# A change to a kernel

A Trainium2 kernel in Tile. Each change is traced through the code before it is run; then its result is given, and at the end why.

## The inputs

From the reference program:

~~~python
D_MODEL = 4096
BATCH = 1
SEQ = 256
DEPTH = 1
N_BRANCHES = 2
POOL_WIDTH = D_MODEL // 2
CONV_WIDTH = D_MODEL // 2
POOL_WINDOWS = (2, 4, 8, 16)
N_POOL_GROUPS = len(POOL_WINDOWS)
POOL_GROUP_DIM = POOL_WIDTH // N_POOL_GROUPS
CONV_K = 3
NORM_EPS = 1e-6
SPLIT_SIZES = (POOL_WIDTH, POOL_WIDTH, CONV_WIDTH, CONV_WIDTH, CONV_WIDTH, CONV_WIDTH,
               N_BRANCHES * D_MODEL)
PROJ_WIDTH = sum(SPLIT_SIZES)
SPLIT_POINTS = tuple(int(v) for v in np.cumsum(SPLIT_SIZES)[:-1])
kernel_name = "hybrid_pool_shortconv_gated_merge"
_drawn_inputs = setup_inputs
def setup_inputs(seed: int = 0) -> dict:
    key = jax.random.key(seed)
    ks = jax.random.split(key, 11)
    d = D_MODEL
    x = jax.random.normal(ks[0], (BATCH, SEQ, d), jnp.float32)
    norm_w = 1.0 + 0.02 * jax.random.normal(ks[1], (DEPTH, d), jnp.float32)
    w_in = jax.random.normal(ks[2], (DEPTH, d, PROJ_WIDTH), jnp.float32) * d ** -0.5
    pool_w = jax.random.normal(ks[3], (DEPTH, N_POOL_GROUPS, POOL_GROUP_DIM, POOL_GROUP_DIM), jnp.float32) * POOL_GROUP_DIM ** -0.5
    pool_scale = 1.0 + 0.1 * jax.random.normal(ks[4], (DEPTH, POOL_WIDTH), jnp.float32)
    conv_w = jax.random.normal(ks[5], (DEPTH, CONV_K, CONV_WIDTH), jnp.float32) * CONV_K ** -0.5
    conv_b = 0.02 * jax.random.normal(ks[6], (DEPTH, CONV_WIDTH), jnp.float32)
    gate_b = 0.02 * jax.random.normal(ks[7], (DEPTH, N_BRANCHES, d), jnp.float32)
    w_branch = jax.random.normal(ks[8], (DEPTH, N_BRANCHES, POOL_WIDTH, d), jnp.float32) * POOL_WIDTH ** -0.5
    w_out = jax.random.normal(ks[9], (DEPTH, d, d), jnp.float32) * d ** -0.5
    final_norm_w = 1.0 + 0.02 * jax.random.normal(ks[10], (d,), jnp.float32)
    return {"x": x, "norm_w": norm_w, "w_in": w_in, "pool_w": pool_w,
            "pool_scale": pool_scale, "conv_w": conv_w, "conv_b": conv_b,
            "gate_b": gate_b, "w_branch": w_branch, "w_out": w_out,
            "final_norm_w": final_norm_w}
def setup_inputs(seed=0):
    import zlib
    import numpy as np
    out = dict(_drawn_inputs(seed))
    spreads = {}
    factors = {'norm_w': 3.857, 'conv_b': 40.237, 'gate_b': 8.0, 'final_norm_w': 8.125, 'pool_scale': 8.0}
    for name, (base, spread) in spreads.items():
        noise = np.random.default_rng([zlib.crc32(name.encode()), seed]).standard_normal(out[name].shape)
        drawn = base * np.exp(spread * noise) if base else spread * noise
        out[name] = __import__('jax').numpy.asarray(drawn.astype(out[name].dtype))
    for name, factor in factors.items():
        out[name] = (out[name] * factor).astype(out[name].dtype)
    return out
~~~

## The kernel

This version passes the check below. Parts that the changes do not touch are left out, as marked.

~~~python
from collections import deque
from contextlib import ExitStack
import concourse.bass as bass
import concourse.tile as tile
from concourse import mybir
from concourse._compat import with_exitstack
from concourse.masks import make_identity
F32 = mybir.dt.float32
F32R = mybir.dt.float32r
BF16 = mybir.dt.bfloat16
AF = mybir.ActivationFunctionType
ALU = mybir.AluOpType
P = 128
T = 256
D = 4096
HALF = D // 2
NU = 1024
NH = 512
EPS = 1e-6
WINDOWS = (2, 4, 8, 16)
KB = 256
ND, NS, NB = 8, 6, 2
CELLS = 15
NRAW = 3
AHEAD = 4
TICK = 6
WARM = 18
TAIL = 3
SIX5 = "PPPPPSPSPSPSPSPS"
FIRST = (0, 1, 8, 2, 9, 3, 10, 11, 4, 12, 13, 5, 14, 6, 15, 7)
OPENED = 12
SIX4 = "PPPPSPSPSPSPSPSP"
SEVEN3 = "PPPSPSPSPSPSPSPS"
EIGHT3 = "PPPSPSPSSPSPSSPS"
EIGHT = "PSPSPSPSPSPSPSPS"
NINE = "PSPSPSPSSPSPSSPS"
NINE_A = "PSPSSPSPSSPSPSPS"
NINE_B = "PSPSPSPSSPSSPSPS"
HOST = "PPPBPPMMPSPSSPSSPSS"
OUT3 = "PSPSPSPSPSPSSPPP"
B0 = "PPPPSSPS"
B1 = "PSPSPSPP"
@with_exitstack
def hybrid_block(ctx: ExitStack, tc: tile.TileContext, x, xc, prm, rows_in, w_in, pool_w, w_branch, w_out, out):
    nc = tc.nc
    xf, of = x[0], out[0]
    gate_b, final_w = rows_in[0:2], rows_in[2]
    pin = tc.keep_in_program_order
    def act(dst, src, func=AF.Copy, **kw):
        return pin(nc.scalar.activation(dst, src, func, **kw))
    def tt(dst, a, b, op):
        return pin(nc.vector.tensor_tensor(out=dst, in0=a, in1=b, op=op))
    def mul(dst, a, b):
        return tt(dst, a, b, ALU.mult)
    def add(dst, a, b):
        return tt(dst, a, b, ALU.add)
    def sub(dst, a, b):
        return tt(dst, a, b, ALU.subtract)
    def stt(dst, a, s, b, op0, op1, **kw):
        return pin(nc.vector.scalar_tensor_tensor(out=dst, in0=a, scalar=s, in1=b, op0=op0, op1=op1, **kw))
    def load(dst, src):
        return pin(nc.sync.dma_start(dst, src))
    def feed(dst, src):
        return pin(nc.scalar.dma_start(dst, src))
    def move(dst, src):
        return pin(nc.gpsimd.dma_start(dst, src))
    def gather(dst, src):
        return pin(nc.gpsimd.dma_start(dst, src, accum_op=ALU.add))
    const = ctx.enter_context(tc.tile_pool(name="const", bufs=1))
    PSUM = bass.MemoryType.PSUM
    psum = ctx.enter_context(tc.tile_pool(name="psum", bufs=1, space=PSUM))
    dram = ctx.enter_context(tc.tile_pool(name="dram", bufs=1, space=bass.MemoryType.DRAM))
    def sb(name, shape, dt=F32):
        return const.tile(shape, dt, name=name)
    arena = sb("arena", [P, (4 * ND + 7 * NS + 8 * (NB - 1)) * KB], F32R)
    ring = sb("ring", [P, CELLS, 2, NH], F32R)
    raw = sb("raw", [P, NRAW, 2 * NU])
    E = sb("E", [P, 2, NU])
    Y = sb("Y", [P, 2, NU])
    sa = sb("sa", [P, 8, P])
    ident = sb("ident", [P, P])
    par = sb("par", [P, 112])
    rin = sb("rin", [P, 3])
    rout = sb("rout", [P, 2])
    ssq = sb("ssq", [P, 2, 4])
    ossq = sb("ossq", [P, 2, 5])
    PE_ = [[psum.tile([P, NH], F32, name=f"sums{t}{n}") for n in range(2)] for t in range(2)]
    PF = [psum.tile([P, NH], F32, name=f"shared{i}") for i in range(4)]
    gates_d = dram.tile([2, 4, P, 2, NU], F32, name="gates_d")
    g_d = dram.tile([2, P, 2, NU], F32, name="g_d")
    y_d = dram.tile([2, 2, P, 4, 2, T], F32, name="y_d")
    m_d = dram.tile([4, P, 4, 2, T], F32, name="m_d")
    o_d = dram.tile([3, P, 2, NU], F32, name="o_d")
    t_d = dram.tile([P, 2, 4, P], F32R, name="t_d")
    xrows = xf.rearrange("(t p) d -> p t d", p=P)
    def norm_col(j):
        return par[:, j:j + 1]
    def tap_col(n, b):
        return par[:, 32 + 16 * n + b:33 + 16 * n + b]
    def bias_col(b):
        return par[:, 80 + b:81 + b]
    def scale_col(b):
        return par[:, 96 + b:97 + b]
    opening = ExitStack()
    ctx.enter_context(opening)
    op = opening.enter_context(tc.tile_pool(name="opening", bufs=1))
    extra = op.tile([P, NS, 2, P], F32R, name="extra")
    bands_open = ExitStack()
    ctx.enter_context(bands_open)
    band_pool = {}
    Q3, Q5, Q6, Q7, A12, A22, A11, A21 = range(8)
    LAST = ("s", NS + NB - 1)
    side = {}
    last_pair = {}
    def open_last(dt):
        stack = ExitStack()
        ctx.enter_context(stack)
        pool = stack.enter_context(tc.tile_pool(name="last", bufs=1, side="right"))
        last_pair.update(stack=stack, tile=pool.tile([P, 8 * KB], dt, name="last_pair"))
    open_last(F32R)
    def place(region):
        kind, i = region
        if kind == "p":
            return 4 * KB * i, 4
        if kind == "y":
            return i[0] * KB, i[1]
        if i < NS:
            return (4 * ND + 7 * i) * KB, 7
        return (4 * ND + 7 * NS + 8 * (i - NS)) * KB, 8
    class Operand:
        def __init__(self, kind, region):
            self.o, room = place(region)
            n = 4 if kind == "P" else room
            self.kind, self.region, self.n = kind, region, n
            self.ready = False
        @property
        def view(self):
            n = self.n
            if self.region == LAST:
                q = last_pair["tile"][:, 0:n * KB]
            else:
                q = arena[:, self.o:self.o + n * KB]
            return q.rearrange("p (a o c) -> p a o c", a=2, o=n)
        def standing(self, k, t):
            i = (0 if self.kind == "P" else 4) + {(1, 0): 0, (1, 1): 1, (0, 0): 2, (0, 1): 3}[k, t]
            if i == self.n:
                e = extra[:, self.region[1]]
                return e[:, 0], e[:, 1]
            return self.view[:, 0, i], self.view[:, 1, i]
        def entry(self, i):
            if self.kind == "P":
                s = side["tile"]
                return (s[:, 0, i], s[:, 1, i]) if i < 4 else (self.view[:, 0, i - 4], self.view[:, 1, i - 4])
            return self.view[:, 0, i], self.view[:, 1, i]
    class Ring:
        def __init__(self):
            self.head, self.live = 0, set()
        def alloc(self, n):
            cells = [(self.head + i) % CELLS for i in range(n)]
            if self.live & set(cells):
                return None
            self.live |= set(cells)
            self.head = (self.head + n) % CELLS
            return cells
        def release(self, cell):
            self.live.remove(cell)
    rg = Ring()
    def runs(cells):
        at = 0
        while at < len(cells):
            n = 1
            while at + n < len(cells) and cells[at + n] == cells[at] + n:
                n += 1
            yield slice(at, at + n), slice(cells[at], cells[at] + n)
            at += n
    def highs(cells, src):
        for i, c in runs(cells):
            act(ring[:, c, 0], src[:, i])
    def lows(cells, src):
        for i, c in runs(cells):
            sub(ring[:, c, 1], src[:, i], ring[:, c, 0].bitcast(F32))
    def high(cell, a=0, b=NH):
        return ring[:, cell, 0, a:b]
    def low(cell, a=0, b=NH):
        return ring[:, cell, 1, a:b]
    def quarters(tile_):
        return tile_.rearrange("p a (b c) -> p (a b) c", c=NH)
    class Step:
        def __init__(self, unit, kind, src=None, op=None, **kw):
            self.unit, self.kind, self.src, self.op = unit, kind, src, op
            self.__dict__.update(kw)
            self.raw = None
            self.prepared = self.halved = False
            self.pre, self.mid = [], []
        def first(self):
            if self.kind == "B":
                return []
            def rounded(cells):
                self.q = self.raw.rearrange("p (i c) -> p i c", i=4)
                self.cells = cells
                if self in steps[:2]:
                    for i in range(4):
                        if self is steps[0] and i == 0:
                            copy(ring[:, cells[0], 0], self.q[:, 0])
                        else:
# ... lines 206 to 209 left out
                else:
                    highs(cells, self.q[:, 0:len(cells)])
            return [(3 if self.kind == "S" else 4, None, rounded)]
        def rest(self):
            if self.kind == "P":
                def rests(_):
                    if self in steps[:2]:
                        for i in range(4):
                            if self is steps[0] and i % 2 == 0:
                                x_low(0, 1 - i // 2)
                            lows(self.cells[i:i + 1], self.q[:, i:i + 1])
                    elif self.halved:
                        for i in (0, 2):
                            lows(self.cells[i:i + 2], self.q[:, i:i + 2])
                    else:
                        lows(self.cells, self.q)
                return [(None, None, rests)] + self.mid
            if self.kind == "S":
                def added(_):
                    q = self.q
                    add(sums[:, 0:2], q[:, 3:4].to_broadcast([P, 2, NH]), q[:, 1:3])
                    lows(self.cells[2:3], q[:, 2:3])
                    add(sums[:, 2], sums[:, 0], q[:, 2])
                    lows(self.cells[0:2], q[:, 0:2])
                    add(sums[:, 3], sums[:, 2], q[:, 0])
                def split(cells):
                    self.sum_cells = cells
                    highs(cells[0:2], sums[:, 0:2])
                    for i in (2, 3):
                        highs(cells[i:i + 1], sums[:, i:i + 1])
                    lows(cells[0:2], sums[:, 0:2])
                    lows(cells[2:4], sums[:, 2:4])
                return [(None, None, added)] + self.mid + [(4, None, split)]
            if self.kind == "B":
                def parts(cells):
                    self.cells = cells
                    highs(cells, quarters(E))
                    lows(cells, quarters(E))
                return [(4, lambda: self.unit.flags.get("base"), parts)]
            def pooled(cells):
                self.pool_cells = cells
                q = quarters(E)[:, 2 * self.g:2 * self.g + 2]
                highs(cells, q)
                lows(cells, q)
            return [(None, None, lambda _: lows(self.cells, self.q)),
                    (2, lambda: self.unit.flags.get(f"pooled{self.g}"), pooled)]
        def groups(self):
            gs = []
            if self is steps[0]:
                for k in (1, 0):
                    for n in (1, 0):
                        cell = self.cells[2 * (1 - k) + 1 - n]
                        h, l = high(cell), low(cell)
                        for i in range(3):
                            for t in range(2):
                                ah, al = self.op.standing(k, t)
                                gs.append([("E", t, n), [((ah, h), (al, h), (ah, l))[i]], ()])
                        gs[-1][2] = [cell]
            elif self.kind == "P":
                for k in (1, 0):
                    for n in reversed(self.halves):
                        cell = self.cells[2 * (1 - k) + 1 - n]
                        for t in self.toks:
                            ah, al = self.op.standing(k, t)
                            gs.append([("E", t, n), [(ah, high(cell)), (ah, low(cell)), (al, high(cell))], ()])
                        if self.final:
                            gs[-1][2] = [cell]
            else:
                d, w = self.cells, self.sum_cells
                prods = {"M1": (A11, d[2], ("F", 0, 0)),
                         "N3": (Q3, d[1], ("E", 0, 0)),
                         "M2": (A12, d[0], ("E", 0, 1)),
                         "N5": (Q5, w[1], ("F", 0, 1)),
                         "N7": (Q7, w[0], ("F", 1, 0)),
                         "N6": (Q6, w[2], ("F", 1, 1)),
                         "N4": (A22, w[3], ("E", 1, 1))}
                order = ("M2", "N3", "N4", "M1", "N7", "N5", "N6") if self.closing else (
                    "M2", "N3", "M1", "N7", "N5", "N6", "N4")
                for nm in order:
                    o, cell, bank = prods[nm]
                    ah, al = self.op.entry(o)
                    mm = [(ah, high(cell)), (ah, low(cell)), (al, high(cell))]
                    gs.append([bank, mm, [cell]])
            return gs
    EB = [("E", t, n) for t in range(2) for n in range(2)]
    FB = [("F", t, n) for t in range(2) for n in range(2)]
    class Join:
        slot, prepared = None, False
    class Unit:
        def __init__(self, name, src, seq, ops, epi, scaled=False, before=None, dst=None):
            self.name, self.scaled, self.before, self.epi, self.dst = name, scaled, before, epi, dst or E
            self.flags = {}
            self.urgent, self.lead = None, 2
            self.pending = deque()
            self.join = Join()
            self.cornered = False
            self.steps = []
            for kind, i in seq:
                self.steps.append(Step(self, kind, src(i), ops[i], toks=(0, 1), halves=(0, 1), final=True,
                                       closing=False))
            self.rotates, self.late = True, False
            self.main = list(self.steps)
            self.main[-1].closing = self.main[-1].kind == "S"
            self.s = any(st.kind == "S" for st in self.steps)
            self.total, self.seen = {}, {}
            for st in self.main:
                if st.kind == "P":
                    for b in EB:
                        self.total[b] = self.total.get(b, 0) + 6
                else:
                    for b in FB + EB:
                        if b != ("E", 1, 0):
                            self.total[b] = self.total.get(b, 0) + 3
        def closed(self, banks):
            return all(self.seen.get(b, 0) == self.total.get(b, 0) for b in banks)
    def bank_of(b):
        kind, t, n = b
        return PF[2 * t + n] if kind == "F" else PE_[t][n]
    def shared(i):
        return PF[i]
    def evacuate(u, t, n):
        kw = dict(scale=rin[:, t:t + 1]) if u.scaled and not u.late else {}
        act(u.dst[:, t, n * NH:(n + 1) * NH], PE_[t][n], **kw)
    CORNER = {("F", 1, 1): 0, ("F", 0, 1): 1, ("F", 0, 0): 2, ("F", 1, 0): 3}
    def copy_corners(u):
        while u.pending and u.join.slot is not None:
            b = u.pending.popleft()
            act(u.join.slot[:, CORNER[b]], bank_of(b))
    def corner_sums(u):
        copy_corners(u)
        if u.cornered or u.pending or u.join.slot is None or not u.closed(FB):
            return
        u.cornered = True
        q = u.join.slot
        add(q[:, 0], q[:, 2], q[:, 0])
        add(q[:, 3], q[:, 0], q[:, 3])
        sub(q[:, 0:2], q[:, 1:2].to_broadcast([P, 2, NH]), q[:, 0::3])
    def combine(u):
        d = u.dst
        if u.s:
# ... lines 350 to 352 left out
            d4 = d.rearrange("p t (n c) -> p t n c", n=2)
            if u.late:
                for t in range(2):
                    gather(d4[:, t], q[:, t])
            elif u.scaled:
                for t in range(2):
                    stt(d4[:, t], q[:, t], rin[:, t:t + 1], d4[:, t], ALU.mult, ALU.add)
            else:
                add(d4, d4, q)
            u.join.prepared = True
        u.flags["base"] = True
        hush[0] = now[0] + (HUSH if u.late else 0)
        quiet[0] = now[0] + QUIET
        if u.urgent:
            u.urgent()
    def corners(d):
        def q(t, n):
            return d[:, t, n * NH:(n + 1) * NH]
        act(q(0, 1), shared(0))
        add(q(1, 0), q(0, 1), shared(3))
        add(q(1, 1), q(1, 0), shared(2))
        sub(d[:, :, 0:NH], shared(1).rearrange("p (o n) -> p o n", o=1).to_broadcast([P, 2, NH]),
            d[:, 1].rearrange("p (n c) -> p n c", n=2))
    def transposes(src, done):
        items = []
        for j in range(4):
            def f(j=j):
                for i in range(2):
                    for t in range(2):
                        c = (2 * j + i) * P
                        pin(nc.tensor.transpose(shared(j)[:, i * T + t * P:i * T + (t + 1) * P],
                                                src[:, t, c:c + P], ident))
                done(j)
            items.append(f)
        return items
    def pairs(items):
        return [lambda a=a, b=b: (a(), b()) for a, b in zip(items[::2], items[1::2])]
    def put(dst, src):
        for k in range(2):
            move(dst[:, :, 1 - k], src.rearrange("p (q k) t -> p q k t", k=2)[:, :, k])
    def chan(tile_):
        return tile_.rearrange("p a n -> p (a n)").rearrange("p (b t) -> p b t", t=T)
    def bankview(j):
        return shared(j).rearrange("p (b t) -> p b t", t=T)
    def gap(n):
        return [None] * n
    units = []
    x_regions = [("p", i) for i in range(ND)] + [("s", i) for i in range(NS + NB)]
    def make_ops(kinds):
        return [Operand(k, r) for k, r in kinds]
    x_ops = make_ops([("P" if r[0] == "p" else "S", r) for r in x_regions])
    y_ops = [make_ops([("P", ("y", (41 * n + 4 * i, 4))) for i in range(5)] +
                      [("S", ("y", (i, 7))) for i in ((61, 68, 75) if n else (34, 20, 27))]) for n in range(2)]
    m_ops = make_ops([("P" if r[0] == "p" else "S", r) for r in x_regions])
    def sequence(text, np_, total, both):
        text = [c for c in text if c in "PS"]
        ns = text.count("S")
        assert len(text) == total
        ss = list(range(np_, np_ + ns))
        ps = list(range(np_)) + list(range(np_ + ns, total))
        assert total - np_ - ns <= both
        return [(c, (ss if c == "S" else ps).pop(0)) for c in text]
    def seq_x(text):
        if text is FIRST:
            return [("P", i) for i in FIRST]
        if text.count("S") > NS + NB:
            ps, ss = list(range(ND - 1)), list(range(ND, ND + NS + NB)) + [ND - 1]
            return [(c, (ss if c == "S" else ps).pop(0)) for c in text]
        return sequence(text, ND, ND + NS + NB, NB)
    def seq_y(text):
        return sequence(text, 8 - text.count("S"), 8, 0)
    def in_unit(name, col, epi, text, **kw):
        units.append(Unit(name, lambda i: w_in[col // NU, i], seq_x(text), x_ops, epi, scaled=True, **kw))
        units[-1].text = text
        return units[-1]
    def side_items():
        i = ND - 1
        def scaled():
            for k in range(2):
                v = sa[:, 6 - 2 * k:8 - 2 * k]
                act(v, v, scale=norm_col(2 * i + k))
        move(sa[:, 4:].rearrange("p o c -> p (o c)"), xc[i])
        return [scaled, None, lambda: sums_s(sa)] + gap(3) + [
            lambda: act(side["tile"][:, 0], sa[:, 0:4]), None,
            lambda: sub(side["tile"][:, 1], sa[:, 0:4], side["tile"][:, 0].bitcast(F32)),
            lambda: move(t_d, side["tile"]), lambda: move(side["tile"], t_d)]
    def silu_y(late):
        def silu(t):
            act(Y[:, t], Y[:, t], AF.Silu, **(dict(scale=rin[:, t:t + 1]) if late else {}))
        return gap(18 if late else 3) + [lambda: silu(0), None, lambda: silu(1)]
    def rescale(d):
        return gap(18) + [lambda: act(d[:, 0], d[:, 0], scale=rin[:, 0:1]), None,
                          lambda: act(d[:, 1], d[:, 1], scale=rin[:, 1:2])]
    def conv_units(c, first):
        base = 2 * HALF + c * NU
        def b_epi(u):
            def copy(j):
                act(chan(Y)[:, 2 * j:2 * j + 2], bankview(j))
            return gap(6) + transposes(E, copy) + [lambda: move(g_d[c], Y)]
        def c_epi(u):
            def copy(j):
                if j == 3:
                    for i in range(4):
                        act(chan(E)[:, 2 * i:2 * i + 2], bankview(i))
            def taps(j):
                v, y = chan(E)[:, 2 * j:2 * j + 2], chan(Y)
                for i in range(2):
                    b = 2 * j + i
                    kb = 8 * c + b
                    act(y[:, b], v[:, i], AF.Identity, scale=tap_col(2, kb), bias=bias_col(kb))
                for s in (1, 2):
                    for i in range(2):
                        b = 2 * j + i
                        kb = 8 * c + b
                        stt(y[:, b, s:], v[:, i, 0:T - s], tap_col(2 - s, kb), y[:, b, s:], ALU.mult, ALU.add)
            items = gap(6) + pairs(transposes(E, copy)) + gap(1)
            for j, n in enumerate((1, 7, 8, 8)):
                items += gap(n) + [lambda j=j: taps(j)]
            return items + [lambda: move(E, g_d[c])] + gap(6) + [lambda: mul(E, E, Y), lambda: put(y_d[1, c], chan(E))]
        u = in_unit(f"cz{c}", base + 3 * HALF, lambda u: silu_y(u.late) + (gap(4) + side_items() if first else []),
                    FIRST if first else SIX4, dst=Y)
        u.rotates, u.late = first, not first
        in_unit(f"cb{c}", base + HALF, b_epi, NINE_B if c else NINE_A).urgent = lambda: mul(E, E, Y)
        u = in_unit(f"cu{c}", base, lambda u: rescale(Y), EIGHT3, dst=Y)
        u.late, u.rotates = True, False
        in_unit(f"cc{c}", base + 2 * HALF, c_epi, NINE_A).urgent = lambda: mul(E, E, Y)
    def pool_units(c):
        u = in_unit(f"pz{c}", HALF + c * NU, lambda u: silu_y(True) + gap(4) + band_items(c), HOST if c else SIX4, dst=Y)
        u.late, u.rotates = True, False
        in_unit(f"pu{c}", c * NU, lambda u: [], EIGHT).urgent = lambda: None
    def band_items(c):
        if c == 0:
            side["stack"].close()
            pool = bands_open.enter_context(tc.tile_pool(name="bands", bufs=1))
            band_pool.update(cnt=pool.tile([P, 2], F32, name="cnt"),
                             bands=pool.tile([P, 2, T], F32R, name="bands"),
                             edge=pool.tile([P, 2, P], F32R, name="edge"),
                             ic=pool.tile([P, 16], F32, name="ic"))
# ... lines 491 to 493 left out
        def scratch(g):
            return sa[:, 4 + 2 * g:6 + 2 * g].rearrange("p o c -> p (o c)")
        def select(q, pattern, base, mult):
            pin(nc.gpsimd.affine_select(out=q, in_=q, pattern=pattern, base=base, channel_multiplier=mult,
                                        compare_op=ALU.is_ge, fill=0.0))
        def trailing():
            for g in range(2):
                w, q = WINDOWS[2 * c + g], scratch(g)[:, 0:P]
                pin(nc.gpsimd.memset(q, 1.0))
                select(q, [[-1, P]], 0, 1)
                select(q, [[1, P]], w - 1, -1)
        def counts():
            for g in range(2):
                pin(nc.vector.tensor_reduce(out=cnt[:, g:g + 1], in_=scratch(g)[:, 0:P], axis=mybir.AxisListType.X,
                                            op=ALU.add))
            pin(nc.vector.tensor_scalar(out=cnt, in0=cnt, scalar1=-1.0, scalar2=None, op0=ALU.mult))
        def leading():
            for g in range(2):
                w, q = WINDOWS[2 * c + g], scratch(g)
                pin(nc.gpsimd.memset(q, 1.0))
                select(q, [[1, T]], 0, -1)
                select(q, [[-1, T]], w - 1, 1)
        def finished():
            for g in range(2):
                w, q = WINDOWS[2 * c + g], scratch(g)
                stt(edge[:, g], ident, -float(w), q[:, 0:P], ALU.mult, ALU.add)
                stt(bands[:, g, 0:P], ident, cnt[:, g:g + 1], q[:, 0:P], ALU.mult, ALU.add)
                pin(nc.vector.tensor_copy(bands[:, g, P:T], q[:, P:T]))
        return [trailing] + gap(4) + [counts, leading] + gap(4) + [finished]
    def band_sums(st):
        c = st.band
# ... lines 525 to 537 left out
        for i in range(2):
            w = WINDOWS[2 * c + i]
            for j in (2 * i, 2 * i + 1):
                act(e[:, 2 * j:2 * j + 2], bankview(j), scale=1.0 / w)
                mul(e[:, 2 * j:2 * j + 2, 0:w - 1], bankview(j)[:, :, 0:w - 1],
                    band_pool["ic"][:, None, 0:w - 1].to_broadcast([P, 2, w - 1]))
            st.unit.flags[f"pooled{i}"] = True
    def mix(st):
        g = st.g
# ... lines 547 to 549 left out
                ab = (k % 2) * T + t * P, (k % 2) * T + (t + 1) * P
                ah, al = high(st.pool_cells[k // 2], *ab), low(st.pool_cells[k // 2], *ab)
                h, l = high(st.cells[k]), low(st.cells[k])
                for i, (a, b) in enumerate(((ah, h), (ah, l), (al, h))):
                    pin(nc.tensor.matmul(o, a, b, start=(k, i) == (0, 0), stop=(k, i) == (3, 2)))
        for q in st.cells + st.pool_cells:
            rg.release(q)
        cs = slice(g * NH, (g + 1) * NH)
        for t in range(2):
            mul(Y[:, t, cs], shared(2 * g + t), Y[:, t, cs])
        if g == 1:
            c = st.c
            def copy(j):
                for i in range(2):
                    b = 2 * j + i
                    act(chan(E)[:, b], bankview(j)[:, i], scale=scale_col(8 * c + b))
            queue.extend(gap(3) + transposes(Y, copy) + [lambda: put(y_d[0, c], chan(E))])
    def gate_unit(n, c):
        def epi(u):
            def bias(t):
                gather(E[:, t], gate_b[n, None, c * NU:(c + 1) * NU].to_broadcast([P, NU]))
            pause = side_items() + gap(3) if (n, c) == (0, 0) else gap(12)
            if (n, c) == (1, 3):
                pause = gap(5) + [lambda: move(Y, gates_d[0, 0])] + gap(6)
            return (rescale(E) if u.late else gap(1)) + [lambda: bias(0), lambda: bias(1)] + pause + [
                lambda: act(E[:, 0], E[:, 0], AF.Sigmoid), None,
                lambda: act(E[:, 1], E[:, 1], AF.Sigmoid), lambda: move(gates_d[n, c], E)]
        text = HOST if (n, c) == (0, 0) else SEVEN3 if (n, c) == (1, 3) else NINE
        u = in_unit(f"g{n}_{c}", 6 * HALF + n * D + c * NU, epi, text)
        u.rotates, u.late = False, (n, c) != (1, 3)
    def spare():
        return last_pair["tile"].rearrange("p (a n) -> p a n", a=2)
    def branch_unit(n, c):
        def epi(u):
            if n == 0:
                return gap(8) + [lambda: mul(Y, E, Y)]
            turned = spare() if c < 3 else Y
            def gated():
                mul(E, E, spare())
                if c == 3:
                    last_pair["stack"].close()
                    open_last(F32R)
                    last_pair["again"] = True
            def copy(j):
                act(chan(turned)[:, 2 * j:2 * j + 2], bankview(j))
            def stored():
                put(m_d[c], chan(turned))
                merged[c] = now[0] + STORED
            return [lambda: move(spare(), gates_d[1, c])] + gap(6) + [gated, lambda: add(E, E, Y), None,
                lambda: c < 3 and move(Y, gates_d[0, c + 1])] + gap(3) + pairs(transposes(E, copy)) + [stored]
        text = B1 if n else B0
        u = Unit(f"b{n}_{c}", lambda i: w_branch[n, c, i], seq_y(text), y_ops[n], epi)
        u.urgent, u.lead, u.rotates = (lambda: None), 3, False
        units.append(u)
    merged = {}
    def out_unit(c):
        cs = slice(c * NU, (c + 1) * NU)
        def start():
            move(Y[:, 0], final_w[None, cs].to_broadcast([P, NU]))
        def epi(u):
            def row(t):
                gather(E[:, t], xrows[:, t, cs])
            def square(t):
                act(Y[:, 1], E[:, t], AF.Square, accum_out=ossq[:, t, c:c + 1])
            return gap(1) + [lambda: row(0), lambda: row(1)] + gap(14) + [
                lambda: square(0), lambda: square(1),
                lambda: mul(E, E, Y[:, 0:1].to_broadcast([P, 2, NU])), lambda: move(o_d[c], E)]
        text = (SIX5, EIGHT, EIGHT, OUT3)[c]
        units.append(Unit(f"o{c}", lambda i: w_out[c, i], seq_x(text), m_ops, epi, before=start))
    def sums_s(st):
        sub(st[:, Q5], st[:, A21], st[:, A22])
        sub(st[:, Q6], st[:, Q5], st[:, A11])
        sub(st[:, Q7], st[:, A11], st[:, A21])
        add(st[:, Q3], st[:, A12], st[:, Q6])
    def copy(dst, src):
        return pin(nc.vector.tensor_copy(dst, src))
    def x_fill(o, st):
        sums_s(st)
        copy(o.view[:, 0], st[:, 0:o.n])
        sub(o.view[:, 1], st[:, 0:o.n], o.view[:, 0].bitcast(F32))
        o.ready = True
    class Fill:
        def __init__(self, o, src, free, ready):
            self.o, self.free, self.ready, self.src = o, free, ready, src
            self.at = self.st = None
            self.phase = self.due = 0
        def fetch(self, st):
            self.at, self.st = now[0], st
            move(st[:, 4:8].rearrange("p o c -> p (o c)"), self.src)
        def advance(self, force):
            o, q = self.o, self.st[:, 0:self.o.n] if self.o.kind == "S" else self.st[:, 4:8]
            if not force and (now[0] < self.due or (self.phase != 1 and now[0] < quiet[0])):
                return False
            if self.phase == 0 and o.kind == "S":
                sums_s(self.st)
                self.phase, self.due = 1, now[0] + 4
            elif self.phase < 2:
                act(o.view[:, 0], q)
                self.phase, self.due = 2, now[0] + 1
            else:
                sub(o.view[:, 1], q, o.view[:, 0].bitcast(F32))
                o.ready = True
                fills.remove(self)
            return True
    stages = [sa]
    fills = deque()
    now, quiet, hush = [0], [0], [0]
    LANDING, STORED, QUIET, HUSH = 8, 7, 5, 14
    def pop_fill(force=None):
        now[0] += 1
        for f in list(fills):
            if f.at is not None and f.free() and (now[0] >= f.at + LANDING or f.o is force):
                if f.advance(f.o is force):
                    break
        used = [f.st for f in fills if f.at is not None]
        nxt = next((f for f in fills if f.at is None), None)
        if nxt is None or not nxt.ready() or now[0] < hush[0]:
            return
        st = next((q for q in stages if not any(q is u for u in used)), None)
        if st is not None:
            nxt.fetch(st)
    conv_units(0, True)
# ... lines 672 to 674 left out
    for c_ in range(4):
        for n_ in range(2):
            gate_unit(n_, c_)
    last_x = units[-1]
    for c in range(4):
        branch_unit(0, c)
# ... lines 681 to 683 left out
    def insert(u, c, owner):
        ms = [Step(owner, "M", pool_w[2 * c + g], g=g, c=c) for g in range(2)]
        main = list(u.main)
        u.steps = [Step(owner, "B", band=c) if k == "B" else ms.pop(0) if k == "M" else main.pop(0)
                   for k in u.text]
# ... lines 689 to 691 left out
    steps = [s for u in units for s in u.steps]
# ... lines 693 to 699 left out
    def freed(o):
        if o.region == LAST:
            return lambda: "again" in last_pair
        return lambda: all(p.left == 0 for p in o.prev)
    warm = op.tile([P, 2 * P], BF16, name="warm")
# ... lines 705 to 709 left out
    def rstd_of(q, r, name):
        a = q.shape[1]
        m = sb(f"{name}_m", [P, a])
        s = sb(f"{name}_s", [P, a])
        pin(nc.vector.tensor_reduce(out=m, in_=q, axis=mybir.AxisListType.X, op=ALU.add))
        pin(nc.vector.tensor_scalar(out=m, in0=m, scalar1=1.0 / D, scalar2=EPS, op0=ALU.mult, op1=ALU.add))
        act(s, m, AF.Sqrt)
        pin(nc.vector.reciprocal(out=r, in_=s))
        mul(m, m, r)
        stt(m, m, -0.5, r, ALU.mult, ALU.mult)
        stt(r, m, 1.5, r, ALU.add, ALU.mult)
    def fetch_rows(c):
        (move if c else load)(E, xrows[:, :, c * NU:(c + 1) * NU])
    def square(c):
        q = E
        act(q[:, 0], q[:, 0], AF.Square, accum_out=ssq[:, 0, c:c + 1])
        stt(q[:, 1], q[:, 1], 1.0, q[:, 1], ALU.mult, ALU.mult, accum_out=ssq[:, 1, c:c + 1])
    first_order = FIRST
    xt = Y.rearrange("p a n -> p (a n)").rearrange("p (s o c) -> p s o c", s=4, c=P)
    def fetch_x(j):
        q, src = xt[:, j % 4].rearrange("p o c -> p (o c)"), xc[first_order[j]]
        if j:
            load(q, src)
        else:
            load(q[:, 0:2 * P], src[:, 0:2 * P])
            feed(q[:, 2 * P:], src[:, 2 * P:])
    staged = [j for j in range(16) if x_ops[first_order[j]].kind == "S"]
    def x_low(j, k):
        i, s = first_order[j], slice(2 - 2 * k, 4 - 2 * k)
        o = x_ops[i]
        stt(o.view[:, 1, s], xt[:, j % 4, s], norm_col(2 * i + k), o.view[:, 0, s].bitcast(F32),
            ALU.mult, ALU.subtract)
    def x_direct(j):
        i = first_order[j]
        o, q = x_ops[i], xt[:, j % 4]
        for k in (1, 0):
            s = slice(2 - 2 * k, 4 - 2 * k)
            act(o.view[:, 0, s], q[:, s], scale=norm_col(2 * i + k))
        if j:
            for k in (1, 0):
                x_low(j, k)
        o.ready = True
    def x_scale(j):
        i = first_order[j]
        q = xt[:, j % 4]
        for k in range(2):
            act(sa[:, 6 - 2 * k:8 - 2 * k], q[:, 2 - 2 * k:4 - 2 * k], scale=norm_col(2 * i + k))
    def x_sums(j):
        o = x_ops[first_order[j]]
        x_fill(o, sa)
        if o.n == 7:
            e = extra[:, o.region[1]]
            copy(e[:, 0], sa[:, A21])
            sub(e[:, 1], sa[:, A21], e[:, 0].bitcast(F32))
    def item(fn, *args):
        return (None, None, lambda _: fn(*args))
    def before(i, fn, *args):
        steps[i].pre.append(item(fn, *args))
# ... lines 768 to 775 left out
    def root():
        rstd_of(ssq, rin[:, 0:2], "rin")
        pin(nc.vector.tensor_scalar(out=rin[:, 2:3], in0=rin[:, 1:2], scalar1=-1.0, scalar2=None, op0=ALU.mult))
# ... lines 779 to 791 left out
    work = deque()
    def lay(i, items):
        work.extend((i, size, guard, fn) for size, guard, fn in items)
    def done(i):
        steps[i].prepared = True
# ... lines 797 to 832 left out
    def flush():
        while queue:
            f = queue.popleft()
            if f:
                f()
    def tick():
        if queue:
            f = queue.popleft()
            if f:
                f()
        pop_fill()
    def multiply(u, st, group):
        b, mm, release = group
        ps = bank_of(b)
        for lhs, rhs in mm:
            n = u.seen.get(b, 0)
            pin(nc.tensor.matmul(ps, lhs, rhs, start=n == 0, stop=n == u.total[b] - 1))
            u.seen[b] = n + 1
        for part in release:
            rg.release(part)
        state["mm"] += len(mm)
    def after_group(u, b, st, hold=False):
        if u is not last:
            if b in u.total and u.closed([b]) and b not in u.flags:
                u.flags[b] = True
                if b[0] == "E":
                    evacuate(u, b[1], b[2])
                else:
                    u.pending.append(b)
        if u.s and u is not last:
            corner_sums(u)
        while state["mm"] >= TICK:
            state["mm"] -= TICK
            tick()
        state["limit"] = state["now"] + min(AHEAD, state["now"] + 1)
        if u.urgent and st is u.steps[-1]:
            state["limit"] = state["now"] + u.lead
        if not hold:
            pump()
    fetch_x(0)
    act(ssq[:, 0, 0:1], ident[:, 0:1])
    pump()
    def room(o):
        return range(o.o, o.o + place(o.region)[1] * KB, KB)
    holders = {c: o for o in x_ops for c in room(o)}
    for ops in (y_ops[0], y_ops[1], m_ops):
        for o in ops:
            o.prev = [holders[c] for c in room(o) if c in holders]
        for o in ops:
            holders.update((c, o) for c in room(o))
    def queue_fills():
        for n in range(2):
            for i in [s.op for s in names[f"b{n}_0"].main]:
                j = y_ops[n].index(i)
                fills.append(Fill(i, y_d[n, j // 4][:, j % 4].rearrange("p k t -> p (k t)"), freed(i),
                                  lambda: True))
        for o in [s.op for s in names["o0"].main]:
            j = m_ops.index(o)
            c = j // 4
            fills.append(Fill(o, m_d[c][:, j % 4].rearrange("p k t -> p (k t)"), freed(o),
                              lambda c=c: c in merged and now[0] >= merged[c]))
    def run_step(u, st):
        if st.kind in "BM":
            (band_sums if st.kind == "B" else mix)(st)
            state["mm"] += 10 if st.kind == "B" else 24
            after_group(u, None, st)
            return
        while not st.op.ready:
            pop_fill(st.op)
        gs = st.groups()
        for i, g in enumerate(gs):
            multiply(u, st, g)
            if i == len(gs) - 1:
                st.op.left -= 1
            after_group(u, g[0], st, st is u.steps[-1] and st.kind == "P" and 3 <= i < len(gs) - 1)
    def open_side():
        stack = ExitStack()
        ctx.enter_context(stack)
        pool = stack.enter_context(tc.tile_pool(name="side", bufs=1))
        side.update(stack=stack, tile=pool.tile([P, 2, 4, P], F32R, name="side"))
    for u in units:
        if u.name == "b0_0":
            last_pair["stack"].close()
            open_last(F32)
        if not u.rotates:
            u.join.slot = quarters(Y if u.name[0] == "g" else spare() if u.name[0] == "b" else E)
        if u is names["g1_0"]:
            bands_open.close()
            open_side()
        if u is last_x:
            side["stack"].close()
            more = ctx.enter_context(tc.tile_pool(name="more", bufs=1))
            stages.append(more.tile([P, 8, P], F32, name="sb"))
            queue_fills()
        if u is last:
            break
        for st in u.steps:
            assert st.prepared, (u.name, st.kind)
            run_step(u, st)
            state["now"] += 1
            if state["now"] == OPENED:
                opening.close()
                sums = ctx.enter_context(tc.tile_pool(name="parts", bufs=1)).tile([P, 4, NH], F32, name="parts")
                open_side()
            pump()
            if u.before and st is u.steps[len(u.steps) * 3 // 4]:
                flush()
                u.before()
        flush()
        combine(u)
        queue.extend(u.epi(u))
        pump()
    parked = {}
    def unpark(c):
        i = len(loaded) + c
        parked[c] = raw[:, i % NRAW].rearrange("p (t n) -> p t n", t=2)
        load(parked[c], o_d[c])
    lead = last.steps[:-TAIL]
    combined = False
    for st in lead:
        assert st.prepared, (last.name, st.kind)
        run_step(last, st)
        state["now"] += 1
        pump()
        if st is lead[len(lead) // 2]:
            flush()
            last.before()
        if not combined and last.closed(FB):
            combined = True
            flush()
            rest = sums.rearrange("p (t a) n -> p t (a n)", t=2)
            move(rest, xrows[:, :, 3 * NU:])
            corners(E)
            root_ = sb("root", [P, 1])
            queue.extend([None] * 4 + [lambda: add(E, E, rest), lambda: act(root_, rin[:, 0:1], AF.Sqrt)])
    flush()
    for c in range(3):
        unpark(c)
    def finish_half(t, n):
        cs = slice(n * NH, (n + 1) * NH)
        add(E[:, t, cs], PE_[t][n], E[:, t, cs])
        act(sa[:, 4 * n:4 * n + 4].rearrange("p o c -> p (o c)"), E[:, t, cs], AF.Square,
            accum_out=ossq[:, t, 3 + n:4 + n])
        mul(rest[:, t, cs], E[:, t, cs], Y[:, 0, cs])
    def finish(t):
        r = rout[:, t:t + 1]
        rstd_of(ossq[:, t:t + 1], r, f"rout{t}")
        for c in range(4):
            v = rest[:, t] if c == 3 else parked[c][:, t]
            if c == 1:
                act(v, v, scale=r)
            else:
                pin(nc.vector.tensor_scalar(out=v, in0=v, scalar1=r, scalar2=None, op0=ALU.mult))
# ... lines 986 to 989 left out
    for t in range(2):
        for ns in ((0, 1),) if t == 0 else ((0,), (1,)):
            for st in tail:
                st.toks, st.halves, st.final = (t,), ns, t == 1
                while not st.op.ready:
                    pop_fill(st.op)
                for g in st.groups():
                    multiply(last, st, g)
            for n in ns:
                finish_half(t, n)
        finish(t)
def kernel(**inputs):
    import numpy as _np
    import concourse.bacc as _bacc
    import concourse.tile as _tile
    from concourse import mybir as _mybir
    from concourse.bass_utils import run_bass_kernel_spmd as _run
    def pairs_of(w):
        k, n = w.shape
        return w.reshape(k // 256, 2, 128, n // 1024, 2, 512)[:, ::-1, :, :, ::-1].transpose(3, 0, 2, 1, 4, 5).reshape(
            n // 1024, k // 256, 128, 2048)
    def channels(a):
        return a.reshape(-1, 128).T
    i = {k: _np.asarray(v) for k, v in inputs.items()}
    x = i["x"]
    data = {
# ... lines 1016 to 1026 left out
    for name, a in data.items():
        a = _np.ascontiguousarray(a)
        arrays[f"in_{name}_dram"] = a
        args.append(nc.dram_tensor(f"in_{name}_dram", a.shape, _mybir.dt.from_np(a.dtype), kind="ExternalInput").ap())
    args.append(nc.dram_tensor("out_0_dram", (1, 256, 4096), _mybir.dt.float32, kind="ExternalOutput").ap())
# ... lines 1032 to 1036 left out
~~~

## The check

Each version is built for the chip and then run in the instruction-level simulator with its race detector on. The run must end, and the outputs must be finite and agree with the reference within bounds. A version can fail by a data race, a semaphore race, a deadlock, NaN or inf, wrong values, a read of memory that it has not written, or a refusal by the build. The simulator fills memory that was never written with NaN and refuses most reads of bytes that still belong to an earlier tile. Tile gives a tile its slot at its first write; tiles of one tag take their slots in the order in which the code first writes them, while other ready work may be reordered; a deadlock over slots is found when the kernel is built.

## Change 1, to the kernel above

~~~diff
--- before.py
+++ after.py
@@ -37,9 +37,11 @@
 NINE_A = "PSPSSPSPSSPSPSPS"
 NINE_B = "PSPSPSPSSPSSPSPS"
 HOST = "PPPBPPMMPSPSSPSSPSS"
+TEN = "PSPSSPSSPSSPSSPS"
 OUT3 = "PSPSPSPSPSPSSPPP"
-B0 = "PPPPSSPS"
+B0 = "PPPPSPSP"
 B1 = "PSPSPSPP"
+B1_LAST = "PSPPSPPP"
 @with_exitstack
 def hybrid_block(ctx: ExitStack, tc: tile.TileContext, x, xc, prm, rows_in, w_in, pool_w, w_branch, w_out, out):
     nc = tc.nc
@@ -88,10 +90,10 @@
     PF = [psum.tile([P, NH], F32, name=f"shared{i}") for i in range(4)]
     gates_d = dram.tile([2, 4, P, 2, NU], F32, name="gates_d")
     g_d = dram.tile([2, P, 2, NU], F32, name="g_d")
+    side_d = dram.tile([2, P, 2, 4, P], F32R, name="side_d")
     y_d = dram.tile([2, 2, P, 4, 2, T], F32, name="y_d")
     m_d = dram.tile([4, P, 4, 2, T], F32, name="m_d")
     o_d = dram.tile([3, P, 2, NU], F32, name="o_d")
-    t_d = dram.tile([P, 2, 4, P], F32R, name="t_d")
     xrows = xf.rearrange("(t p) d -> p t d", p=P)
     def norm_col(j):
         return par[:, j:j + 1]
@@ -122,8 +124,8 @@
         kind, i = region
         if kind == "p":
             return 4 * KB * i, 4
-        if kind == "y":
-            return i[0] * KB, i[1]
+        if kind == "q":
+            return (4 * ND + 14 + 4 * i) * KB, 4
         if i < NS:
             return (4 * ND + 7 * i) * KB, 7
         return (4 * ND + 7 * NS + 8 * (i - NS)) * KB, 8
@@ -298,7 +300,7 @@
     class Unit:
         def __init__(self, name, src, seq, ops, epi, scaled=False, before=None, dst=None):
             self.name, self.scaled, self.before, self.epi, self.dst = name, scaled, before, epi, dst or E
-            self.flags = {}
+            self.flags, self.text = {}, None
             self.urgent, self.lead = None, 2
             self.pending = deque()
             self.join = Join()
@@ -396,13 +398,14 @@
         return shared(j).rearrange("p (b t) -> p b t", t=T)
     def gap(n):
         return [None] * n
-    units = []
+    units, tens = [], []
     x_regions = [("p", i) for i in range(ND)] + [("s", i) for i in range(NS + NB)]
     def make_ops(kinds):
         return [Operand(k, r) for k, r in kinds]
     x_ops = make_ops([("P" if r[0] == "p" else "S", r) for r in x_regions])
-    y_ops = [make_ops([("P", ("y", (41 * n + 4 * i, 4))) for i in range(5)] +
-                      [("S", ("y", (i, 7))) for i in ((61, 68, 75) if n else (34, 20, 27))]) for n in range(2)]
+    y_ops = [make_ops([("P", ("p", i)) for i in range(6)] + [("S", ("s", i)) for i in (0, 1)]),
+             make_ops([("P", r) for r in (("p", 6), ("p", 7), ("q", 0), ("q", 1), ("q", 2))] +
+                      [("S", ("s", i)) for i in (6, 4, 5)])]
     m_ops = make_ops([("P" if r[0] == "p" else "S", r) for r in x_regions])
     def sequence(text, np_, total, both):
         text = [c for c in text if c in "PS"]
@@ -415,8 +418,12 @@
     def seq_x(text):
         if text is FIRST:
             return [("P", i) for i in FIRST]
-        if text.count("S") > NS + NB:
-            ps, ss = list(range(ND - 1)), list(range(ND, ND + NS + NB)) + [ND - 1]
+        ns = text.count("S")
+        if ns > NS + NB:
+            ps, ss = list(range(16 - ns)), list(range(ND, 16)) + [ND - 1]
+            if text is TEN:
+                tens.append(text)
+                ss = [ND - 2 + len(tens) % 2] + ss[:-1] + [ND - 1 - len(tens) % 2]
             return [(c, (ss if c == "S" else ps).pop(0)) for c in text]
         return sequence(text, ND, ND + NS + NB, NB)
     def seq_y(text):
@@ -425,17 +432,14 @@
         units.append(Unit(name, lambda i: w_in[col // NU, i], seq_x(text), x_ops, epi, scaled=True, **kw))
         units[-1].text = text
         return units[-1]
-    def side_items():
-        i = ND - 1
+    def side_items(i=ND - 1):
         def scaled():
             for k in range(2):
                 v = sa[:, 6 - 2 * k:8 - 2 * k]
                 act(v, v, scale=norm_col(2 * i + k))
-        move(sa[:, 4:].rearrange("p o c -> p (o c)"), xc[i])
-        return [scaled, None, lambda: sums_s(sa)] + gap(3) + [
+        return [lambda: move(sa[:, 4:].rearrange("p o c -> p (o c)"), xc[i])] + gap(7) + [scaled, None, lambda: sums_s(sa)] + gap(3) + [
             lambda: act(side["tile"][:, 0], sa[:, 0:4]), None,
-            lambda: sub(side["tile"][:, 1], sa[:, 0:4], side["tile"][:, 0].bitcast(F32)),
-            lambda: move(t_d, side["tile"]), lambda: move(side["tile"], t_d)]
+            lambda: sub(side["tile"][:, 1], sa[:, 0:4], side["tile"][:, 0].bitcast(F32))]
     def silu_y(late):
         def silu(t):
             act(Y[:, t], Y[:, t], AF.Silu, **(dict(scale=rin[:, t:t + 1]) if late else {}))
@@ -568,13 +572,20 @@
         def epi(u):
             def bias(t):
                 gather(E[:, t], gate_b[n, None, c * NU:(c + 1) * NU].to_broadcast([P, NU]))
-            pause = side_items() + gap(3) if (n, c) == (0, 0) else gap(12)
+            pause = gap(12)
             if (n, c) == (1, 3):
                 pause = gap(5) + [lambda: move(Y, gates_d[0, 0])] + gap(6)
-            return (rescale(E) if u.late else gap(1)) + [lambda: bias(0), lambda: bias(1)] + pause + [
+            items = (rescale(E) if u.late else gap(1)) + [lambda: bias(0), lambda: bias(1)] + pause + [
                 lambda: act(E[:, 0], E[:, 0], AF.Sigmoid), None,
                 lambda: act(E[:, 1], E[:, 1], AF.Sigmoid), lambda: move(gates_d[n, c], E)]
-        text = HOST if (n, c) == (0, 0) else SEVEN3 if (n, c) == (1, 3) else NINE
+            if (n, c) == (0, 0):
+                sides = []
+                for i in range(ND - 2, ND):
+                    sides += side_items(i) + [lambda i=i: move(side_d[i - ND + 2], side["tile"])]
+                items += gap(len(sides) - len(items))
+                items = [lambda a=a, b=b: (a and a(), b and b()) for a, b in zip(items, sides + gap(len(items)))]
+            return items
+        text = HOST if (n, c) == (0, 0) else SEVEN3 if (n, c) == (1, 3) else NINE if (n, c) == (1, 0) else TEN
         u = in_unit(f"g{n}_{c}", 6 * HALF + n * D + c * NU, epi, text)
         u.rotates, u.late = False, (n, c) != (1, 3)
     def spare():
@@ -597,7 +608,7 @@
                 merged[c] = now[0] + STORED
             return [lambda: move(spare(), gates_d[1, c])] + gap(6) + [gated, lambda: add(E, E, Y), None,
                 lambda: c < 3 and move(Y, gates_d[0, c + 1])] + gap(3) + pairs(transposes(E, copy)) + [stored]
-        text = B1 if n else B0
+        text = (B1_LAST if c == 3 else B1) if n else B0
         u = Unit(f"b{n}_{c}", lambda i: w_branch[n, c, i], seq_y(text), y_ops[n], epi)
         u.urgent, u.lead, u.rotates = (lambda: None), 3, False
         units.append(u)
@@ -929,6 +940,8 @@
         for st in u.steps:
             assert st.prepared, (u.name, st.kind)
             run_step(u, st)
+            if u.text is TEN and st.kind == "S" and st.op in x_ops[:ND] and st is not u.steps[-1]:
+                move(side["tile"], side_d[ND - 1 - x_ops.index(st.op)])
             state["now"] += 1
             if state["now"] == OPENED:
                 opening.close()
~~~

### Trace

1. Hunks in order:
   - New texts `TEN` and `B1_LAST`; `B0` changed, with one S step fewer.
   - DRAM `side_d` replaces `t_d`.
   - `place` gains kind "q" and loses "y".
   - `Unit` gets `text=None`.
   - `y_ops` moves to new arena regions.
   - `seq_x` handles ten S steps through `tens`.
   - `side_items(i)` loads `sa` from inside the list and drops the DRAM round trip.
   - The g0_0 epilogue builds side sums for operands 6 and 7 and stores them in `side_d`.
   - Gates other than g0_0, g1_0 and g1_3 use `TEN`.
   - b1_3 uses `B1_LAST`.
   - After an early side S step, `side` is reloaded from `side_d`.

2. `TEN` = P S P S S P S S P S S P S S P S: ten S, six P. `ps = range(6)`; the base `ss` is 8..15 plus 7. For the first TEN unit, `len(tens)` is 1, so `ss = [7] + 8..15 + [6]`; for the second it is `[6] + 8..15 + [7]`. Each has ten entries, and with P 0..5 covers all sixteen operands once. The nine-S case still gives `ps = range(7)` and ends in 7.

3. Does `side` hold the right operand at each use? Creation order is g0_0, g1_0, g0_1, g1_1, g0_2, g1_2, g0_3, g1_3. g1_0 (`NINE`) ends on 7. g0_1 starts on 7; then `move(side["tile"], side_d[ND - 1 - 7])` loads entry 0, which `side_d[i - ND + 2]` filled for i=6. Its last S is 6 and `st is not u.steps[-1]` skips a reload. g1_1 starts on 6, loads entry 1 (operand 7) and ends on 7. The alternation runs on to the fifth TEN unit, g0_3, which starts on 7 and ends on 6. g1_3 uses `SEVEN3`, seven S from 8..14, without `side`. The pairing agrees throughout.

4. Are the `side_d` entries written before they are read? One `side_items` list has 1+7+3+3+3 = 17 entries; with the store 18, so 36 for two. The gate list is 21+2+12+4 = 39. `gap(36-39)` is empty, and the zip covers 39 because `sides` is padded. All run during g1_0, which has (7·24+9·21)/6, about 59 ticks. Operand 7's sums end at tick 35 and its use is g1_0's step 15, past tick 50. Both stores precede g0_1 in program order, and `flush()` guarantees it. Tile orders DRAM tile accesses as well as the SBUF ones.

5. Which tile do those items write? The lambdas read `side["tile"]` when they run. The queue is filled at the end of g0_0, and `open_side()` runs at the head of g1_0 before any tick, so they see the new tile. The close at `last_x` follows g0_3, the last reader.

6. Late `sa` load: in cz0 the list is now 6+4 entries, the load, seven gaps, then `scaled` at about tick 19 and `sub` at 27, while cb0 needs operand 7 only in its last step. In g0_0 the load of operand 7 overwrites `sa[:, 4:]` after operand 6's `sub` in program order; Tile makes that DMA wait. Band scratch in `sa` was flushed with an earlier unit. `fills` uses `sa` only from g1_3 on.

7. Is `side` legal as a matmul operand without the round trip? ACT and VectorE write it directly into an F32R tile, exactly how `Fill.advance` makes its arena operands. The DMAs join F32R to F32R on the gpsimd queue, where the Trainium skill's DMA page allows a cast too.

8. Operand 6 as S: `entry` takes Q3, Q5, Q6, Q7 from `side` and A12, A22, A11 from the arena at i-4. `scaled` uses `norm_col(2*i+k)` on the halves `x_direct` scales. Right values.

9. Do the y regions overlap? In KB blocks, y0 uses p0..p5 = 0..23, s0 = 32..38, s1 = 39..45. y1 uses p6, p7 = 24..31, q = 46..57, s6 = 74..81, s4 = 60..66, s5 = 67..73. The arena has 32+42+8 = 82 blocks, so everything fits disjointly. `o.prev` is taken block by block from `holders`, so q1 waits for both x s2 and x s3, and m s3 waits for q1, q2 and x s3.

10. `B0` = PPPPSPSP gives P 0..5, S 6, 7, matching six P and two S operands. `B1` has three S: 5, 6, 7. `B1_LAST` has two S, so `ps` is 0..5 and operand 5, kind S, is used as P. `standing` asks for 4..7; s6 gives `n = 8`, so A21 is in the view and `extra`, long released, is not touched. `Fill` writes `st[:, 0:8]`, so that entry is filled. A seven-block region would have failed here; this one closes.

11. b0 now ends on P, so its F banks close at step 6. Could that meet older work? b1_c's epilogue has 17 entries with the transposes into shared banks at entries 15 and 16. Four P steps give 96 matmuls, 16 ticks, so both pairs issue before the first S step. `spare()` is stored at tick 17, before corner copies at tick 23 or later. E is evacuated at step 7, after those reads. In b1_3 the corners close at step 4, after about 15 ticks; b0's `combine` has by then read `spare()`.

12. Counts: each bank's `total` follows the S and P kinds, so start and stop land right; for `B0` and `B1_LAST`, `closing` is False, as it already was for `B1`. Could preparation stall? Two S steps take 14 of 15 cells and release their own; `HOST` has the same "SPSSPSS" density. `pump` is left out and is not guessed at.

13. Can fills hang? y fills precede m fills; at b0_0 every x operand has been used, so `free()` holds. o0 begins after b1_3 has used all eight y1 operands. Setup of `left` is in lines left out.

14. Nothing traced leads to a failure. The riskiest access is operand 5 of y1 used as P in b1_3, closed by `return (4 * ND + 7 * NS + 8 * (i - NS)) * KB, 8`; next is the `side` reload, closed by the `tens` alternation. The forecast is a pass, with residual doubt over the unseen preparation schedule.

Verdict before the run: it passes the check (chance of passing: 83 in 100).

### Result

The version passed the check. It also gave the right result on a Trainium2 chip.

## Why change 1 passed

A near version read memory that it had not written, or went out of bounds:

~~~text
RuntimeError: Attempt to read data for sbuf tensor side_628 (id: 22) accessed memory that's uninitialized
~~~

From that version to this one (the hunks that bear on the fault; 6 others are left out):

~~~diff
--- before.py
+++ after.py
@@ -416,6 +419,10 @@
         if text is FIRST:
             return [("P", i) for i in FIRST]
-        if text.count("S") > NS + NB:
-            ps, ss = list(range(ND - 1)), list(range(ND, ND + NS + NB)) + [ND - 1]
+        ns = text.count("S")
+        if ns > NS + NB:
+            ps, ss = list(range(16 - ns)), list(range(ND, 16)) + [ND - 1]
+            if text is TEN:
+                tens.append(text)
+                ss = [ND - 2 + len(tens) % 2] + ss[:-1] + [ND - 1 - len(tens) % 2]
             return [(c, (ss if c == "S" else ps).pop(0)) for c in text]
         return sequence(text, ND, ND + NS + NB, NB)
@@ -426,15 +433,12 @@
         units[-1].text = text
         return units[-1]
-    def side_items():
-        i = ND - 1
+    def side_items(i=ND - 1):
         def scaled():
             for k in range(2):
                 v = sa[:, 6 - 2 * k:8 - 2 * k]
                 act(v, v, scale=norm_col(2 * i + k))
-        move(sa[:, 4:].rearrange("p o c -> p (o c)"), xc[i])
-        return [scaled, None, lambda: sums_s(sa)] + gap(3) + [
-            lambda: act(Y[:, 0, 0:4*P].bitcast(F32R), sa[:, 0:4].rearrange('p o c -> p (o c)')), None,
-            lambda: sub(side["tile"][:, 1], sa[:, 0:4], side["tile"][:, 0].bitcast(F32)),
-            lambda: move(t_d[:, 0].rearrange('p o c -> p (o c)'), Y[:, 0, 0:4*P].bitcast(F32R)), lambda: move(side["tile"], t_d)]
+        return [lambda: move(sa[:, 4:].rearrange("p o c -> p (o c)"), xc[i])] + gap(7) + [scaled, None, lambda: sums_s(sa)] + gap(3) + [
+            lambda: act(side["tile"][:, 0], sa[:, 0:4]), None,
+            lambda: sub(side["tile"][:, 1], sa[:, 0:4], side["tile"][:, 0].bitcast(F32))]
     def silu_y(late):
         def silu(t):
@@ -569,11 +573,18 @@
             def bias(t):
                 gather(E[:, t], gate_b[n, None, c * NU:(c + 1) * NU].to_broadcast([P, NU]))
-            pause = side_items() + gap(3) if (n, c) == (0, 0) else gap(12)
+            pause = gap(12)
             if (n, c) == (1, 3):
                 pause = gap(5) + [lambda: move(Y, gates_d[0, 0])] + gap(6)
-            return (rescale(E) if u.late else gap(1)) + [lambda: bias(0), lambda: bias(1)] + pause + [
+            items = (rescale(E) if u.late else gap(1)) + [lambda: bias(0), lambda: bias(1)] + pause + [
                 lambda: act(E[:, 0], E[:, 0], AF.Sigmoid), None,
                 lambda: act(E[:, 1], E[:, 1], AF.Sigmoid), lambda: move(gates_d[n, c], E)]
-        text = HOST if (n, c) == (0, 0) else SEVEN3 if (n, c) == (1, 3) else NINE
+            if (n, c) == (0, 0):
+                sides = []
+                for i in range(ND - 2, ND):
+                    sides += side_items(i) + [lambda i=i: move(side_d[i - ND + 2], side["tile"])]
+                items += gap(len(sides) - len(items))
+                items = [lambda a=a, b=b: (a and a(), b and b()) for a, b in zip(items, sides + gap(len(items)))]
+            return items
+        text = HOST if (n, c) == (0, 0) else SEVEN3 if (n, c) == (1, 3) else NINE if (n, c) == (1, 0) else TEN
         u = in_unit(f"g{n}_{c}", 6 * HALF + n * D + c * NU, epi, text)
         u.rotates, u.late = False, (n, c) != (1, 3)
@@ -930,4 +941,6 @@
             assert st.prepared, (u.name, st.kind)
             run_step(u, st)
+            if u.text is TEN and st.kind == "S" and st.op in x_ops[:ND] and st is not u.steps[-1]:
+                move(side["tile"], side_d[ND - 1 - x_ops.index(st.op)])
             state["now"] += 1
             if state["now"] == OPENED:
~~~

It holds where `side` could most easily have been read too early. In `side_items`, `act(side["tile"][:, 0], sa[:, 0:4])` fills the high half. Two entries later, `sub(side["tile"][:, 1], sa[:, 0:4], side["tile"][:, 0].bitcast(F32))` reads that same half to form the low half. `open_side()` gives a fresh tile, so this `act` is what makes the read legal.

The near version sent the `act` to `Y[:, 0, 0:4*P].bitcast(F32R)` and left the `sub` unchanged, so the `sub` read bytes of `side` that nothing had written. The message, "sbuf tensor side_628 ... accessed memory that's uninitialized", names that tensor. The instruction is likely the first `sub` on a fresh `side`. The near version's `move(side["tile"], t_d)` comes only afterwards. The rule comes from the check: unwritten bytes must as a rule not be read.

The new sharing also holds. Both `side_d` entries are stored from `side` after its `sub`, in the epilogue entries that run during `g1_0`. The first S step of the first TEN unit takes operand 7, left in `side`, then `move(side["tile"], side_d[ND - 1 - x_ops.index(st.op)])` brings in operand 6 from entry 0. `len(tens) % 2` flips this in each later TEN unit.

The trace in hindsight. Steps 3 to 5 decided it: the operand in `side` at each use, both stores before the first reload, and the tile named when the lambdas run. Recounted, they stand: 36 side entries against 39 gate entries, and 357 matmuls in `g1_0`, about 59 ticks.

Step 7 saw `side` written directly but did not test that `[:, 0]` is written before the `sub` reads it, which is where the near version broke.

Step 11 is false in "after about 15 ticks". The four steps before the last S hold 24+21+24+24 = 93 matmuls, so that step starts after 15 or 16 ticks. The first F bank closes at 102 and the last at 111, ticks 17 and 18. The conclusion survives.

Steps 12 and 13 rested on the unseen `pump` and setup of `left`. The pass settles both doubts for this build.

To carry over. When a change removes or redirects the fill of a staged high and low pair, check that the half the subtraction reads is written under that same tile's name first; when a staged tile is then shared between operands, follow which operand it holds at each use.
